# A change to a kernel

A Trainium2 kernel in Tile. Each change is traced through the code before it is run; then its result is given, and at the end why.

## The inputs

From the reference program:

~~~python
D_MODEL = 1024
BATCH = 1
SEQ = 1024
DEPTH = 1
GRID_W = 64
CTX_LEN = 256
D_HYENA = D_MODEL // 2
SHORT_CONV = 3
FILTER_BANDS = 16
FILTER_EMB = 1 + 2 * FILTER_BANDS
FILTER_ORDER = 64
DECAY_TARGET = 1e-2
FAST_DECAY_PCT = 0.3
SLOW_DECAY_PCT = 1.5
HEAD_DIM = 64
D_ATTN = D_MODEL // 2
N_HEADS = D_ATTN // HEAD_DIM
N_KV_HEADS = N_HEADS // 4
GQA_GROUP = N_HEADS // N_KV_HEADS
D_KV = N_KV_HEADS * HEAD_DIM
WINDOW = 128
BLOCK = 128
NB_SIDE = WINDOW // BLOCK
KEYS_PER_BLOCK = (2 * NB_SIDE + 1) * BLOCK
ROPE_BASE = 10000.0
NEG_INF = -1e30
N_BRANCHES = 2
IN_SPLITS = (3 * D_HYENA, 3 * D_HYENA + D_ATTN, 3 * D_HYENA + D_ATTN + D_KV, 3 * D_HYENA + D_ATTN + 2 * D_KV)
IN_COLS = IN_SPLITS[-1] + N_BRANCHES * D_MODEL
N_GROUPS = 4
EXPERTS_PER_GROUP = 4
N_EXPERTS = N_GROUPS * EXPERTS_PER_GROUP
TOP_K = 2
D_EXPERT = D_MODEL // 4
LN_EPS = 1e-5
DEEPNORM_ALPHA = (2.0 * DEPTH) ** 0.25
DEEPNORM_BETA = (8.0 * DEPTH) ** -0.25
~~~

The reference program's inputs, by name, type and shape:

~~~text
x: float32 [1, 1024, 1024]
c: float32 [1, 1024]
ctx: float32 [1, 256, 1024]
c_ctx: float32 [1024]
ada_w: float32 [1, 1024, 6144]
ada_b: float32 [1, 6144]
w_in: float32 [1, 1024, 4352]
hy_conv_w: float32 [1, 3, 1, 1536]
hy_conv_b: float32 [1, 1536]
hy_w1: float32 [1, 33, 64]
hy_b1: float32 [1, 64]
hy_w2: float32 [1, 64, 64]
hy_b2: float32 [1, 64]
hy_w3: float32 [1, 64, 64]
hy_b3: float32 [1, 64]
hy_w4: float32 [1, 64, 1024]
hy_freq: float32 [1, 64]
hy_bias: float32 [1, 512]
attn_sinks: float32 [1, 8]
w_branch_hy: float32 [1, 512, 1024]
w_branch_attn: float32 [1, 512, 1024]
w_out: float32 [1, 1024, 1024]
ln1_g: float32 [1, 1024]
ln1_b: float32 [1, 1024]
w_group: float32 [1, 1024, 4]
b_group: float32 [1, 4]
w_router: float32 [1, 1024, 16]
b_router: float32 [1, 16]
w_gate_e: float32 [1, 16, 1024, 256]
w_up_e: float32 [1, 16, 1024, 256]
w_down_e: float32 [1, 16, 256, 1024]
ln2_g: float32 [1, 1024]
ln2_b: float32 [1, 1024]
~~~

## The kernel

This version passes the check below. Parts that the changes do not touch are left out, as marked.

~~~python
import math
import numpy as np
from contextlib import ExitStack
import concourse.bass as bass
import concourse.tile as tile
from concourse import mybir
F32 = mybir.dt.float32
F32R = mybir.dt.float32r
BF16 = mybir.dt.bfloat16
I32 = mybir.dt.int32
AF = mybir.ActivationFunctionType
OP = mybir.AluOpType
AX = mybir.AxisListType.X
PSUM = bass.MemoryType.PSUM
DRAM = bass.MemoryType.DRAM
P = 128
# ... lines 17 to 19 left out
KD = 8
CTX = 256
DH = 512
NE = 16
DE = 256
# ... lines 25 to 30 stand in the diff
NEG = -1e30
PI = math.pi
# ... lines 33 to 49 left out
    C, S = np.cos(np.outer(t, th)), np.sin(np.outer(t, th))
# ... lines 51 to 62 left out
def _constants():
    f32 = np.float32
    c = {}
    fw = np.zeros((7, 128, 2, 3, 128), f32)
# ... lines 67 to 77 left out
    c["k_fw"], c["k_iv"] = fw.reshape(7, 128, 768), iv.reshape(7, 128, 1024)
    pf = np.zeros((128, 2, 2, 4, 128), f32)
    pi = np.zeros((128, 2, 2, 256), f32)
    for i, phi in enumerate((0, PI)):
        V, Vs, Ha, Hb, G = _packed(phi)
        for s, m in enumerate((V, Vs, Ha, Hb)):
            pf[:, i, 0, s], pf[:, i, 1, s] = _hl(m)
        G = G / 16
        pi[:, i, 0], pi[:, i, 1] = _hl(np.concatenate([G, G if i == 0 else -G], 1))
    c["k_pf"], c["k_pi"] = pf.reshape(128, 2048), pi.reshape(128, 1024)
    tt = np.linspace(0.0, 1.0, L).astype(f32)
    w = (f32(2.0 * PI) * np.arange(L, dtype=f32) / f32(L)).astype(f32)
    bands = np.linspace(1e-4, 15.0, 16).astype(f32)
    bw = (bands[None] * w[:, None]).astype(f32).astype(np.float64)
    z = np.concatenate([tt[:, None], np.cos(bw), -np.sin(bw)], 1).astype(f32)
# ... lines 93 to 99 stand in the diff
    ang = ang.astype(f32).astype(np.float64)
    pair = (np.arange(128) % 64) // 2
    sgn = np.where(np.arange(128) % 2 == 0, -1.0, 1.0)
    c["k_rope"] = np.stack([np.cos(ang).T[pair], np.sin(ang).T[pair] * sgn[:, None]], 1).astype(f32).reshape(128, 2048)
    q, kk = np.arange(128)[:, None], np.arange(128)[None]
    prev, nxt = np.where(kk >= q, 0.0, NEG), np.where(kk <= q, 0.0, NEG)
    z128 = np.zeros((128, 128))
    masks = np.concatenate([z128, z128, prev, z128, nxt, z128, z128, prev, z128, z128, z128, z128, z128, z128, nxt], 1)
    c["k_mask"] = masks.astype(f32)
    small = np.zeros((128, 128 + 128 + 16 + 4 + 16 + 16 + 3), f32)
# ... lines 110 to 120 left out
def _arrays(inp):
# ... lines 122 to 125 left out
    a["ada_w"] = g["ada_w"][0]
    col = lambda v: v.reshape(-1, 128).T
# ... lines 128 to 130 left out
    a["cols"] = np.concatenate(
        [np.stack([col(g["c"][0]), col(g["c_ctx"])], 2).reshape(128, 16), col(ab[:2048]),
         col(cw[0]), col(cw[1]), col(cw[2]), col(g["hy_conv_b"][0]), col(g["hy_bias"][0]),
         dup(g["hy_b1"][0]), dup(g["hy_b2"][0]), dup(g["hy_b3"][0]), dup(g["hy_freq"][0])], 1)
    a["rows"] = np.stack([g["ln1_g"][0], g["ln1_b"][0], g["ln2_g"][0], g["ln2_b"][0]])
    a["srow"] = np.concatenate([g["b_group"][0], g["b_router"][0], g["attn_sinks"][0]])[None]
    a["ada_b2"] = ab[2048:].reshape(4, 1, 1024)
    a["w_in"] = g["w_in"][0].reshape(8, 128, 34, 128).transpose(2, 1, 0, 3).reshape(34, 128, 1024)
    hw = np.zeros((128, 128 * 3 + 512), g["hy_w1"].dtype)
    w1 = g["hy_w1"][0]
    hw[:33, :64], hw[33:66, 64:128] = w1, w1
    for i, n in enumerate(("hy_w2", "hy_w3")):
        o = 128 * (i + 1)
        hw[:64, o:o + 64], hw[64:, o + 64:o + 128] = g[n][0], g[n][0]
    hw[:64, 384:], hw[64:, 384:] = g["hy_w4"][0][:, :512], g["hy_w4"][0][:, 512:]
    a["hyw"] = hw
    wb = np.concatenate([g["w_branch_hy"][0], g["w_branch_attn"][0]], 0)
    a["w_br"] = wb.reshape(8, 128, 8, 128).transpose(2, 1, 0, 3).reshape(8, 128, 1024)
    a["w_out"] = g["w_out"][0]
    wr = np.concatenate([g["w_group"][0], g["w_router"][0]], 1)
    a["w_rt"] = wr.reshape(8, 128, 20).transpose(1, 0, 2).reshape(128, 160)
    e4 = lambda w: w.reshape(NE, 8, 128, DE).transpose(0, 2, 1, 3)
    gu = np.stack([e4(g["w_gate_e"][0]), e4(g["w_up_e"][0])], 3)
    a["w_gu"] = gu.reshape(NE * 128, 8 * 512)
    a["w_dn"] = g["w_down_e"][0].reshape(NE, 2, 128, D).transpose(0, 2, 1, 3).reshape(NE * 128, 2 * D)
    return {k: np.ascontiguousarray(v) for k, v in a.items()}
def weave(*streams):
    st = [[g, float(n), 0] for g, n in streams]
    while st:
        st.sort(key=lambda s: s[2] / s[1])
        s = st[0]
        try:
            next(s[0])
            s[2] += 1
        except StopIteration:
            st.remove(s)
def run(g):
    for _ in g:
        pass
class K:
    def __init__(self, tc, A, out, dbg=None):
        self.tc, self.nc, self.A, self.out = tc, tc.nc, A, out
# ... lines 173 to 178 left out
        mm(ps, whi, xhi, start=first, stop=False)
        mm(ps, whi, xlo, start=False, stop=False)
        mm(ps, wlo, xhi, start=False, stop=last)
# ... lines 182 to 192 left out
    def build(self):
        tc, nc, A = self.tc, self.nc, self.A
        with ExitStack() as es:
            cst = es.enter_context(tc.tile_pool(name="cst", bufs=1, reuse_waits="tile"))
            self.dram = es.enter_context(tc.tile_pool(name="dram", bufs=1, space=DRAM, reuse_waits="tile"))
            self.sml = es.enter_context(tc.tile_pool(name="sml", bufs=4, reuse_waits="tile"))
# ... lines 199 to 203 left out
            cols = cst.tile([P, 16 + 16 + 48 + 4 + 4], F32, name="cols")
            nc.sync.dma_start(cols, A["cols"])
            self.cols = cols
# ... lines 207 to 215 left out
            self.onec = cst.tile([P, 1], F32, name="onec")
            nc.vector.memset(self.onec, 1.0)
            self.nrm = cst.tile([P, 4], F32, name="nrm")
            dt = lambda s, n: self.dram.tile(s, F32, name=n)
            self.d_gate = [dt([P, 1024], f"d_gate{i}") for i in range(16)]
# ... lines 221 to 227 stand in the diff
            self.d_ids = dt([NE * ROWS_E, 1], "d_ids")
            self.d_ov = self.dram.tile([NOV, 2], I32, name="d_ov")
            self.d_hy = [dt([P, 1024], f"d_hy{i}") for i in range(4)]
            self.d_row = dt([4, 1024], "d_row")
            with tc.tile_pool(name="hT", bufs=1, side="right", reuse_waits="tile") as hp:
                self.hT = [[hp.tile([P, 1024], F32R, name=f"hT{s}{k}") for k in range(KD)] for s in range(2)]
                cps = ExitStack()
                cp = cps.enter_context(tc.tile_pool(name="cT", bufs=1, side="right", reuse_waits="tile"))
                self.cT = [[cp.tile([P, 2, 256], F32R, name=f"cT{s}{k}") for k in range(4)] for s in range(2)]
# ... lines 237 to 245 stand in the diff
            self.phase_moe()
    def phase_start(self):
        tc, nc, A = self.tc, self.nc, self.A
        with ExitStack() as es:
# ... lines 250 to 255 stand in the diff
                nc.sync.dma_start(x, A["x"][t * P:(t + 1) * P])
                mu, rs = self.stats(sb, x, f"x{t}")
                n = sb.tile([P, 1024], F32, name=f"xn{t}", tag="xn", bufs=8)
                nc.vector.tensor_scalar(n, x, mu, rs, op0=OP.subtract, op1=OP.mult)
                xn.append(n)
            s2 = sb.tile([P, 8, 2], F32, name="s2", bufs=1)
            nc.scalar.activation(s2, cols[:, :16].rearrange("p (k c) -> p k c", c=2), AF.Silu)
            self.silc = self.sml.tile([P, 8], F32, name="silc", bufs=1)
            nc.vector.tensor_copy(self.silc, s2[:, :, 0])
            pm = ps.tile([P, 16, 2], F32, name="pm", bufs=1)
            for k in range(KD):
                w = sb.tile([P, 2048], F32, name=f"aw{k}", tag="aw", bufs=3)
                nc.sync.dma_start(w, A["ada_w"][k * P:(k + 1) * P, :2048])
                for j in range(16):
                    nc.tensor.matmul(pm[:, j], w[:, j * P:(j + 1) * P], s2[:, k], start=(k == 0 and j == 0),
                                     stop=(k == KD - 1), skip_group_check=True)
            ad = self.sml.tile([P, 16, 2], F32, name="ad", bufs=1)
            nc.vector.tensor_add(ad, pm, cols[:, 16:32].unsqueeze(2).to_broadcast([P, 16, 2]))
            nc.vector.tensor_scalar(ad[:, 8:], ad[:, 8:], 1.0, None, op0=OP.add)
            for g in range(2):
                for k in range(KD):
                    pt = ps.tile([P, 512], F32, name="pt")
                    for i in range(4):
# ... lines 279 to 285 stand in the diff
                nc.sync.dma_start(x, A["ctx"][t * P:(t + 1) * P])
                mu, rs = self.stats(sb, x, f"c{t}")
                n = sb.tile([P, 1024], F32, name=f"cn{t}", tag="xn", bufs=8)
                nc.vector.tensor_scalar(n, x, mu, rs, op0=OP.subtract, op1=OP.mult)
                cn.append(n)
            for k in range(4):
                pt = ps.tile([P, 512], F32, name="pt")
                for kk in range(2):
                    for i in range(2):
                        o = kk * 256 + i * P
                        nc.tensor.transpose(pt[:, o:o + P], cn[i][:, (2 * k + kk) * P:(2 * k + kk + 1) * P], self.ident)
                for kk in range(2):
                    self.mod_split(sb, pt[:, kk * 256:(kk + 1) * 256], ad, 2 * k + kk, 1,
                                   self.cT[0][k][:, kk], self.cT[1][k][:, kk])
    def mod_split(self, sb, pt, ad, k, c, hi, lo):
        nc = self.nc
        t = sb.tile([P, 512], F32, name="hm", tag="hm", bufs=3)
        t = t[:, :pt.shape[-1]]
# ... lines 304 to 319 stand in the diff
            for h in range(2):
                pt = ps.tile([P, 512], F32, name="pf", tag="pf")
                nc.tensor.matmul(pt, hw[:kk, l * P:(l + 1) * P], cur[:, h * 512:(h + 1) * 512], start=True, stop=True)
                nc.scalar.activation(arg[:, h * 512:(h + 1) * 512], pt, AF.Identity, bias=fb[:, l:l + 1], scale=fr)
            t = sb.tile([P, 1024], F32, name=f"tn{l}", tag="tn", bufs=1)
            nc.vector.tensor_scalar(t, arg, 1.0 / (2 * PI), MAGIC, op0=OP.mult, op1=OP.add)
            nc.vector.tensor_scalar(t, t, MAGIC, None, op0=OP.subtract)
            nc.vector.scalar_tensor_tensor(arg, t, -TWO_PI_HI, arg, op0=OP.mult, op1=OP.add)
            nc.vector.scalar_tensor_tensor(arg, t, -TWO_PI_LO, arg, op0=OP.mult, op1=OP.add)
            nc.vector.tensor_scalar(arg, arg, 3.1415925, -3.1415925, op0=OP.min, op1=OP.max)
# ... lines 330 to 369 stand in the diff
        self.split(hi, lo, raw)
        return hi, lo
    def proj(self, pp, w, cb, ctx=None):
        whi, wlo = w
        for g in range(2):
            ps = pp.tile([P, 512], F32, name="pj", tag="pj")
            for k in range(KD):
                self.mm3(ps, whi[:, k], wlo[:, k], self.hT[0][k][:, g * 512:(g + 1) * 512],
                         self.hT[1][k][:, g * 512:(g + 1) * 512], k == 0, k == KD - 1)
            cb(g, ps)
            yield
        if ctx is not None:
            ps = pp.tile([P, 512], F32, name="pjc", tag="pj")
            for k in range(KD):
                self.mm3(ps[:, :256], whi[:, k], wlo[:, k], self.cT[0][k // 2][:, k % 2], self.cT[1][k // 2][:, k % 2],
                         k == 0, k == KD - 1)
            ctx(ps[:, :256])
            yield
    def att_tiles(self, at):
# ... lines 389 to 395 stand in the diff
            sb = es.enter_context(tc.tile_pool(name="qk_sb", bufs=1, reuse_waits="tile"))
            pp = es.enter_context(tc.tile_pool(name="qk_ps", bufs=3, space=PSUM, reuse_waits="tile"))
# ... lines 398 to 407 left out
            run(self.proj(pp, self.load_w(A["w_in"][16], "k"),
                          lambda g, ps: nc.scalar.activation(kb[:, g * 512:(g + 1) * 512], ps, AF.Copy),
                          lambda ps: nc.scalar.activation(kb[:, 1024:], ps, AF.Copy)))
            rotate(kb)
            for v in range(2):
                for o in range(2):
                    src = kb[v * 64:(v + 1) * 64]
                    own, hi, lo = slice(v * 64, v * 64 + 64), self.kk[0][v], self.kk[1][v]
                    dst = own if o == 0 else slice(64 - v * 64, 128 - v * 64)
                    nc.scalar.activation(hi[dst], src, AF.Copy)
                    nc.vector.tensor_sub(lo[dst], src, hi[own].bitcast(F32))
            vb = sb.tile([P, 1280], F32, name="vb", tag="kvb")
            run(self.proj(pp, self.load_w(A["w_in"][17], "v"),
                          lambda g, ps: nc.scalar.activation(vb[:, g * 512:(g + 1) * 512], ps, AF.Copy),
                          lambda ps: nc.scalar.activation(vb[:, 1024:], ps, AF.Copy)))
            for t0 in range(0, 10, 4):
                n = min(4, 10 - t0)
                pt = pp.tile([P, 4, 2, 64], F32, name="vtp", tag="pt", bufs=2)
                for i in range(n):
                    nc.tensor.transpose(pt[:, i].rearrange("p v c -> p (v c)"), vb[:, (t0 + i) * P:(t0 + i + 1) * P],
                                        self.ident)
# ... lines 429 to 435 stand in the diff
                rotate(qb)
                for v in range(2):
                    own, oth = slice(v * 64, v * 64 + 64), slice(64 - v * 64, 128 - v * 64)
                    q = self.qs[2 * c + v]
# ... lines 440 to 511 stand in the diff
            W = min(n + 2, 8) * P - k0
            kv = c // 2
            sp = pp.tile([P, 1536], F32, name="sp", tag="sp", bufs=1)
            for a in range(2):
                win = sp[:, 512 - W:512] if a == 0 else sp[:, 1024:1024 + W]
                ctx = sp[:, 512:768] if a == 0 else sp[:, 768:1024]
                q = self.qs[2 * c + a][:, n * P:(n + 1) * P]
# ... lines 519 to 526 stand in the diff
                src = sp[:, 512 - W:768] if a == 0 else sp[:, 768:1024 + W]
                if a == 0:
# ... lines 529 to 531 left out
                nc.vector.tensor_tensor_reduce(p[:, a, :T], src, mk[:, o:o + T], 1.0, self.sink[:, h0 + a:h0 + a + 1],
                                               OP.add, OP.max, m[:, a:a + 1])
            nc.vector.tensor_scalar(m[:, 2:4], m[:, 0:2], -1.0, None, op0=OP.mult)
            nc.vector.tensor_sub(m[:, 4:6], self.sink[:, h0:h0 + 2], m[:, 0:2])
            for a in range(2):
                nc.scalar.activation(p[:, a, :T], p[:, a, :T], AF.Exp, bias=m[:, 2 + a:3 + a], accum_out=m[:, 6 + a:7 + a])
            nc.scalar.activation(m[:, 4:6], m[:, 4:6], AF.Exp)
            nc.vector.tensor_add(m[:, 6:8], m[:, 6:8], m[:, 4:6])
            nc.vector.reciprocal(m[:, 6:8], m[:, 6:8])
            for a in range(2):
                nc.gpsimd.tensor_scalar(p[:, a, :T], p[:, a, :T], m[:, 6 + a:7 + a], None, op0=OP.mult)
            st[i] = (p, k0, W)
        def values(i):
# ... lines 545 to 549 left out
            po = pp.tile([P, 256], F32, name="po", tag="po", bufs=1)
            first = True
            for j0 in range(0, len(ch), 2):
                g = ch[j0:j0 + 2]
                pt = pp.tile([P, 512], F32, name="pt", tag="pt", bufs=2)
                for i2, cc in enumerate(g):
                    for a in range(2):
                        o = i2 * 256 + a * P
                        nc.tensor.transpose(pt[:, o:o + P], p[:, a, cc[a]:cc[a] + P], self.ident)
# ... lines 559 to 561 left out
                nc.scalar.activation(th[:, :N], pt[:, :N], AF.Copy)
                nc.vector.tensor_sub(tl[:, :N], pt[:, :N], th[:, :N].bitcast(F32))
                for i2, cc in enumerate(g):
                    for x in (th, tl):
# ... lines 566 to 580 stand in the diff
            yield
            if i > 0:
                values(i - 1)
            yield
# ... lines 585 to 601 stand in the diff
        stt = nc.vector.scalar_tensor_tensor
        def pair(z, n):
            h, l = R2(n + "h"), R2(n + "l")
            self.split(h, l, z)
            return h, l
        def tree_c(T):
            AB, ab, cn = T8("AB"), T4("ab"), T2("cn")
            add(AB[:, :4], T[:, :4], T[:, 4:])
            sub(AB[:, 4:], T[:, :4], T[:, 4:])
            add(ab[:, :2], AB[:, 0:2], AB[:, 2:4])
            sub(ab[:, 2:], AB[:, 0:2], AB[:, 2:4])
            add(cn[:, 0], ab[:, 0], ab[:, 1])
            sub(cn[:, 1], ab[:, 0], ab[:, 1])
            m = T2("m")
# ... lines 616 to 650 left out
        def load_g(i):
            G = sb.tile([P, 2, 2, 256], F32R, name=f"G{i}", tag="G", bufs=2)
# ... lines 653 to 666 left out
        def inv(i, Y):
            G = load_g(i)
            h, l = Y
            ps = pp.tile([P, 2, 256], F32, name="inv", tag="iv", bufs=2)
            for c in range(2):
                cs = slice(c * P, (c + 1) * P)
# ... lines 673 to 675 left out
        def combine(pl, mi, w):
            nd, m, e = T4("nd"), T2("cm"), T2("ce")
            mf, ef = m.rearrange("p a b -> p (a b)"), e.rearrange("p a b -> p (a b)")
            copy(m, mi, AF.Copy)
            n2 = nd.rearrange("p (h c) x -> p h c x", h=2)
            add(n2[:, 0], pl, m)
            sub(m, pl, m)
            mv, ev = (x.rearrange("p c (r t) -> p c r t", r=2) for x in (m, e))
            copy(ev[:, :, 0], mv[:, :, 1], AF.Copy, scale=math.sin(w))
# ... lines 685 to 691 stand in the diff
            V = T8("V")
            for t in range(0, 8, 2):
                ps = bank("vt")
                for i in range(2):
                    for c in range(2):
                        o = (t + i) * P
                        nc.tensor.transpose(ps[:, i, c * P:(c + 1) * P],
# ... lines 699 to 706 stand in the diff
            nB = []
            for i in range(2):
                Y = leaf(4 + i, lv[i], lh[i])
                yield
                nB.append(inv(4 + i, Y))
                yield
# ... lines 713 to 719 stand in the diff
            hh, hl = pair(lh[3], "zh")
            vh, vl = pair(lv[3], "zv")
            Yd = T2("Yd")
            for i in range(2):
                ps = bank("pk")
                for s in range(2):
                    self.mm3(ps[:, s], PF[:, i, 0, 2 + s], PF[:, i, 1, 2 + s], hh[:, i], hl[:, i], True, True)
                H = T2("H")
                copy(H, ps, AF.Copy)
                ps = bank("pk")
                for s in range(2):
                    self.mm3(ps[:, s], PF[:, i, 0, s], PF[:, i, 1, s], vh[:, i], vl[:, i], True, True)
                t = T2("t1")
                mul(t, ps, H)
# ... lines 734 to 738 left out
            for c in range(2):
                cs = slice(c * P, (c + 1) * P)
                for i in range(2):
                    self.mm3(c256[:, c], Yh[:, i, cs], Yl[:, i, cs], PG[:, i, 0], PG[:, i, 1], i == 0, i == 1)
            m, c512 = T2("cm"), T4("c512")
            copy(m, n256, AF.Copy)
            add(c512[:, 0:2], c256, m)
            sub(c512[:, 2:4], c256, m)
            yield
            cy = T8("cy")
            nBv = nB.rearrange("p (h c) (r t) -> p h c r t", h=2, r=2)
            for J, op in ((0, add), (1, sub)):
                for j in range(2):
# ... lines 752 to 759 stand in the diff
            N = []
            for s in range(2):
                zh, zv = tree_n2(Hn, s), tree_n2(V, s)
                pm = []
                for i in range(2):
                    Y = leaf(2 * s + i, zv[i], zh[i])
                    yield
                    pm.append(inv(2 * s + i, Y))
                    yield
                N.append(combine(pm[0], pm[1], PI / 8 if s == 0 else 5 * PI / 8))
            d, ff = T4("d"), T4("ff")
            sub(d, N[0], N[1])
            add(N[0], N[0], N[1])
            dv = d.rearrange("p (h c) (r t) -> p h c r t", h=2, r=2)
            fv = ff.rearrange("p (R c) (h t) -> p R c h t", R=2, h=2)
# ... lines 775 to 781 stand in the diff
                add(o, cy[:, 4 * R:4 * R + 2].rearrange("p c (h t) -> p c h t", h=2), pr(lo[:, :, :, R]))
                stt(y[:, :, R * 512 + 256:R * 512 + 512], ff[:, 2 * R:2 * R + 2], S, cy[:, 4 * R + 2:4 * R + 4],
                    op0=OP.mult, op1=OP.add)
            yield
            for c in range(2):
                g = 2 * f + c
                v, x0 = T4("v2"), T4("x0")
                v, x0 = (a.rearrange("p a b -> p (a b)") for a in (v, x0))
                nc.sync.dma_start(v, self.d_v[g])
                nc.sync.dma_start(x0, self.d_x0[g])
# ... lines 792 to 798 stand in the diff
        with tc.tile_pool(name="mg", bufs=1, side="right", reuse_waits="tile") as mp:
            mg = [[mp.tile([P, 1024], F32R, name=f"mg{s}{k}") for k in range(8)] for s in range(2)]
            with ExitStack() as es:
                self.wpools(es)
                sb = es.enter_context(tc.tile_pool(name="m_sb", bufs=2, reuse_waits="tile"))
                pp = es.enter_context(tc.tile_pool(name="m_ps", bufs=2, space=PSUM, reuse_waits="tile"))
                yb = [[sb.tile([P, 1024], F32R, name=f"yb{s}{k}", bufs=1) for k in range(8)] for s in range(2)]
                for k in (4, 5, 6, 7, 0, 1, 2, 3):
                    r = sb.tile([P, 1024], F32, name="yr", tag="yr")
                    nc.sync.dma_start(r, self.d_hy[k] if k < 4 else self.d_at[k - 4])
                    self.split(yb[0][k], yb[1][k], r)
                for j in range(8):
                    w = self.load_w(A["w_br"][j], f"b{j}")
# ... lines 812 to 817 left out
                    for h in range(2):
                        hs = slice(h * 512, (h + 1) * 512)
# ... lines 820 to 835 left out
    def phase_out(self, mg):
        tc, nc, A = self.tc, self.nc, self.A
# ... lines 838 to 842 left out
        with ExitStack() as es:
            wo_p = es.enter_context(tc.tile_pool(name="wo", bufs=1, reuse_waits="tile"))
            sb = es.enter_context(tc.tile_pool(name="o_sb", bufs=2, reuse_waits="tile"))
            pp = es.enter_context(tc.tile_pool(name="o_ps", bufs=2, space=PSUM, reuse_waits="tile"))
# ... lines 847 to 856 left out
            wr = wo_p.tile([P, 8, 20], F32, name="wr")
# ... lines 858 to 863 left out
            for t in range(NT):
# ... lines 865 to 867 left out
                for h in range(2):
                    hs = slice(h * 512, (h + 1) * 512)
                    ps = pp.tile([P, 512], F32, name="po", tag="po", bufs=3)
# ... lines 871 to 876 left out
                x1 = sb.tile([P, 1024], F32, name="x1", tag="x1")
# ... lines 878 to 886 left out
                for q in range(2):
                    pt = pp.tile([P, 4, P], F32, name="pt", tag="pt", bufs=2)
# ... lines 889 to 902 left out
    def route(self, pp, lg, t0, t1):
        nc, sml = self.nc, self.sml
        G = t1 - t0
# ... lines 906 to 927 left out
        pr, ig = new([G, 4, 4]), new([G, 4])
# ... lines 929 to 968 left out
    def plan_rest(self, sb, pp):
# ... lines 970 to 974 left out
        fb = sb.tile([P, 1], BF16, name="ovf", bufs=1)
# ... lines 976 to 983 left out
        at = sb.tile([P, 1], I32, name="ova", bufs=1)
# ... lines 985 to 1003 left out
    def rest(self, g2):
        tc, nc, A = self.tc, self.nc, self.A
        ds = bass.ds
        n = nc.values_load(self.nov[0:1, 0:1], min_val=0, max_val=16)
        with ExitStack() as es:
            sb = es.enter_context(tc.tile_pool(name="v_sb", bufs=1))
            pp = es.enter_context(tc.tile_pool(name="v_ps", bufs=1, space=PSUM))
            with tc.For_i(0, n) as i:
# ... lines 1012 to 1023 left out
                pt = pp.tile([P, 8, P], F32, name="vpt")
# ... lines 1025 to 1039 left out
                for h in range(2):
                    hs = slice(h * 512, (h + 1) * 512)
# ... lines 1042 to 1047 left out
    def phase_moe(self):
        tc, nc, A = self.tc, self.nc, self.A
        es0 = ExitStack()
        g2 = self.brow(es0.enter_context(tc.tile_pool(name="g2", bufs=1)), self.d_row[3], "g2")
        with ExitStack() as es:
            sb = es.enter_context(tc.tile_pool(name="e_sb", bufs=2, reuse_waits="tile"))
            pp = es.enter_context(tc.tile_pool(name="e_ps", bufs=2, space=PSUM, reuse_waits="tile"))
# ... lines 1055 to 1063 left out
            for e in range(NE):
                raw = []
# ... lines 1066 to 1078 left out
    def expert(self, pp, sb, toki, idi, w, g2):
# ... lines 1080 to 1089 left out
        for k in range(4):
            pt = pp.tile([P, 2, 256], F32, name="pt", tag="pt", bufs=2)
# ... lines 1092 to 1108 left out
        hh = sb.tile([P, 2, 256], F32R, name="hh", tag="hh")
        hl = sb.tile([P, 2, 256], F32R, name="hl", tag="hl")
        self.split(hh, hl, sg)
        for s in range(2):
            y = sb.tile([P, 1024], F32, name="y", tag="y", bufs=3)
            for h in range(2):
                hs = slice(h * 512, (h + 1) * 512)
                ps = pp.tile([P, 512], F32, name="py", tag="py", bufs=2)
# ... lines 1117 to 1122 left out
    def final(self):
        tc, nc, A = self.tc, self.nc, self.A
        stt = nc.vector.scalar_tensor_tensor
        with ExitStack() as es:
            sb = es.enter_context(tc.tile_pool(name="f_sb", bufs=2, reuse_waits="tile"))
            lg_ = self.brow(sb, A["rows"][2], "l2g")
            lb_ = self.brow(sb, A["rows"][3], "l2b")
            for t in range(NT):
                x1 = sb.tile([P, 1024], F32, name="x1", bufs=8)
# ... lines 1132 to 1150 left out
    A = {n: nc.dram_tensor(n, a.shape, mybir.dt.from_np(a.dtype), kind="ExternalInput").ap() for n, a in arrays.items()}
# ... lines 1152 to 1156 left out
~~~

## The check

Each version is built for the chip and then run in the instruction-level simulator with its race detector on. The run must end, and the outputs must be finite and agree with the reference within bounds. A version can fail by a data race, a semaphore race, a deadlock, NaN or inf, wrong values, a read of memory that it has not written, or a refusal by the build. The simulator fills memory that was never written with NaN and refuses most reads of bytes that still belong to an earlier tile. Tile gives a tile its slot at its first write; tiles of one tag take their slots in the order in which the code first writes them, while other ready work may be reordered; a deadlock over slots is found when the kernel is built.

## Change 1, to the kernel above

~~~diff
--- before.py
+++ after.py
@@ -25,6 +25,7 @@
 CAP = 256
 ROWS_E = 1024
 PAD_ID = 2048
+NG_A = 6
 NOV = 96
 LN_EPS = 1e-5
 ALPHA = 2.0 ** 0.25
@@ -93,7 +94,8 @@
     c["k_z"] = np.concatenate([z.T, z[::-1].T], 0).astype(f32)
     deltas = np.abs(np.linspace(math.log(1e-2) / 1.5, math.log(1e-2) / 0.3, DH).astype(f32))
     dec = np.exp(-(tt[:, None] * deltas[None]).astype(f32).astype(np.float64)).astype(f32)
-    c["k_dec"] = np.stack([dec, dec[::-1]], 0).reshape(2, 8, 128, DH).transpose(1, 2, 0, 3).reshape(8, 128, 2 * DH)
+    dec = np.stack([dec, dec[::-1]], 0).reshape(2, 8, 128, 2, 256)
+    c["k_dec"] = dec.transpose(1, 3, 2, 0, 4).reshape(8, 2, 128, 512)
     pos = np.arange(L)
     inv = (f32(10000.0) ** (-np.arange(0, 32, 2, dtype=f32) / f32(32))).astype(f32)
     ang = np.concatenate([(pos // 64).astype(f32)[:, None] * inv, (pos % 64).astype(f32)[:, None] * inv], 1)
@@ -221,7 +223,7 @@
             self.d_v = [dt([P, 1024], f"d_v{i}") for i in range(4)]
             self.d_x0 = [dt([P, 1024], f"d_x0{i}") for i in range(4)]
             self.d_at = [dt([P, 1024], f"d_at{i}") for i in range(4)]
-            self.d_h = [[dt([P, 8 * 256], f"d_h{i}{j}") for j in range(2)] for i in range(2)]
+            self.d_hd = dt([P, 1024], "d_hd")
             self.d_x1 = [dt([P, 1024], f"d_x1{i}") for i in range(8)]
             self.d_h2 = dt([L, D], "d_h2")
             self.d_y = dt([2 * L, D], "d_y")
@@ -237,9 +239,7 @@
                 self.phase_start()
                 with tc.tile_pool(name="att", bufs=1, reuse_waits="tile") as at:
                     self.att_tiles(at)
-                    self.phase_qkv()
-                    cps.close()
-                    self.phase_u()
+                    self.phase_qkv(cps)
                     self.phase_att()
                 self.phase_hyena()
             self.phase_merge()
@@ -250,6 +250,7 @@
             sb = es.enter_context(tc.tile_pool(name="st_sb", bufs=2, reuse_waits="tile"))
             ps = es.enter_context(tc.tile_pool(name="st_ps", bufs=2, space=PSUM, reuse_waits="tile"))
             cols = self.cols
+            self.filter_mlp(sb, ps)
             xn = []
             for t in range(NT):
                 x = sb.tile([P, 1024], F32, name=f"x{t}", tag="x", bufs=3)
@@ -279,7 +280,6 @@
                         nc.tensor.transpose(pt[:, i * P:(i + 1) * P], xn[4 * g + i][:, k * P:(k + 1) * P], self.ident)
                     self.mod_split(sb, pt, ad, k, 0, self.hT[0][k][:, g * 512:(g + 1) * 512],
                                    self.hT[1][k][:, g * 512:(g + 1) * 512])
-            self.filter_time(sb, ps)
             cn = []
             for t in range(2):
                 x = sb.tile([P, 1024], F32, name=f"cx{t}", tag="x", bufs=3)
@@ -304,16 +304,15 @@
         nc.scalar.activation(t, pt, AF.Identity, bias=ad[:, k, c:c + 1], scale=ad[:, 8 + k, c:c + 1])
         nc.vector.tensor_copy(hi, t)
         nc.vector.tensor_sub(lo, t, hi.bitcast(F32))
-    def filter_time(self, sb, ps):
+    def filter_mlp(self, sb, ps):
         nc, A, cols = self.nc, self.A, self.cols
         z = sb.tile([66, 1024], F32, name="z", bufs=1)
-        nc.sync.dma_start(z, A["k_z"])
-        hw = sb.tile([P, 896], F32, name="hw", bufs=1)
-        nc.sync.dma_start(hw, A["hyw"])
-        o = 16 + 16 + 36 + 12 + 4
-        fr = cols[:, o + 3:o + 4]
+        nc.scalar.dma_start(z, A["k_z"])
+        hw = sb.tile([P, 384], F32, name="hw", bufs=1)
+        nc.scalar.dma_start(hw, A["hyw"][:, :384])
+        fr = cols[:, 87:88]
         fb = sb.tile([P, 3], F32, name="fb", bufs=1)
-        nc.vector.tensor_scalar(fb, cols[:, o:o + 3], fr, None, op0=OP.mult)
+        nc.vector.tensor_scalar(fb, cols[:, 84:87], fr, None, op0=OP.mult)
         cur, kk = z, 66
         for l in range(3):
             arg = sb.tile([P, 1024], F32, name=f"arg{l}", tag="arg", bufs=1)
@@ -330,40 +329,13 @@
             cur = sb.tile([P, 1024], F32, name=f"hd{l}", tag="hd", bufs=1)
             nc.scalar.activation(cur, arg, AF.Sin)
             kk = P
-        acc = sb.tile([P, 512], F32, name="acc", bufs=1)
-        for j in range(8):
-            dec = sb.tile([P, 2, 512], F32, name="dec", bufs=2)
-            nc.sync.dma_start(dec, A["k_dec"][j].rearrange("p (s c) -> p s c", s=2))
-            f = sb.tile([P, 2, 512], F32, name="fw", bufs=2)
-            sq = sb.tile([P, 2, 512], F32, name="sq", bufs=1)
-            for s in range(2):
-                pt = ps.tile([P, 512], F32, name="pf", tag="pf")
-                nc.tensor.matmul(pt, cur[s * 64:(s + 1) * 64, j * P:(j + 1) * P], hw[s * 64:(s + 1) * 64, 384:],
-                                 start=True, stop=True)
-                nc.vector.tensor_mul(f[:, s], pt, dec[:, s])
-                nc.scalar.activation(sq[:, s], f[:, s], AF.Square)
-            hh = sb.tile([P, 2, 512], F32, name="hh", bufs=1)
-            nc.vector.tensor_add(hh[:, 0], f[:, 0], f[:, 1])
-            nc.vector.tensor_sub(hh[:, 1], f[:, 0], f[:, 1])
-            for i in range(2):
-                for c in range(2):
-                    nc.gpsimd.dma_start(self.d_h[i][c][:, j * 256:(j + 1) * 256], hh[:, i, c * 256:(c + 1) * 256])
-            if j == 0:
-                nc.gpsimd.tensor_tensor(acc, sq[:, 0], sq[:, 1], op=OP.add)
-            else:
-                nc.gpsimd.tensor_tensor(acc, acc, sq[:, 0], op=OP.add)
-                nc.gpsimd.tensor_tensor(acc, acc, sq[:, 1], op=OP.add)
-        pn = ps.tile([P, 4], F32, name="pn", bufs=1)
-        for c in range(4):
-            nc.tensor.matmul(pn[:, c:c + 1], acc[:, c * P:(c + 1) * P], self.onec, start=True, stop=True)
-        nc.vector.tensor_scalar(self.nrm, pn, 1e-6, None, op0=OP.add)
-        nc.scalar.activation(self.nrm, self.nrm, AF.Sqrt)
-        nc.vector.reciprocal(self.nrm, self.nrm)
-    def wpools(self, es):
+        nc.sync.dma_start(self.d_hd, cur)
+    def wpools(self, es, wr_bufs=2):
+        self.wr_bufs = wr_bufs
         self.wp = es.enter_context(self.tc.tile_pool(name="wp", bufs=2, reuse_waits="tile"))
     def load_w(self, src, nm):
         nc = self.nc
-        raw = self.wp.tile([P, 8, P], F32, name="wr" + nm, tag="wr")
+        raw = self.wp.tile([P, 8, P], F32, name="wr" + nm, tag="wr", bufs=self.wr_bufs)
         nc.sync.dma_start(raw, src.rearrange("p (k c) -> p k c", k=8))
         hi = self.wp.tile([P, 8, P], F32R, name="wh" + nm, tag="wh")
         lo = self.wp.tile([P, 8, P], F32R, name="wl" + nm, tag="wl")
@@ -389,7 +361,7 @@
         self.kk = [[at.tile([P, 1280], F32R, name=f"kk{s}{v}") for v in range(2)] for s in range(2)]
         self.vst = at.tile([P, 10, 2, P], F32R, name="vst")
         self.qs = [at.tile([P, 1024], F32R, name=f"qs{h}") for h in range(8)]
-    def phase_qkv(self):
+    def phase_qkv(self, cps):
         tc, nc, A = self.tc, self.nc, self.A
         with ExitStack() as es:
             self.wpools(es)
@@ -429,7 +401,10 @@
                 hi, lo = self.vst[:, t0:t0 + n, :, :64], self.vst[:, t0:t0 + n, :, 64:]
                 nc.scalar.activation(hi, pt[:, :n], AF.Copy)
                 nc.vector.tensor_sub(lo, pt[:, :n], hi.bitcast(F32))
+            cps.close()
+            ap = es.enter_context(tc.tile_pool(name="ad2", bufs=1, side="right", reuse_waits="tile"))
             for c in range(4):
+                self.mod_row(ap, pp, c)
                 qb = sb.tile([P, 1024], F32, name=f"qb{c}", tag="qb", bufs=2)
                 run(self.proj(pp, self.load_w(A["w_in"][12 + c], f"q{c}"),
                               lambda g, ps: nc.scalar.activation(qb[:, g * 512:(g + 1) * 512], ps, AF.Copy)))
@@ -440,72 +415,68 @@
                     nc.scalar.activation(q[own], qb[own], AF.Copy, scale=0.125)
                     nc.vector.scalar_tensor_tensor(q[oth], qb[own], 0.125, q[own].bitcast(F32), op0=OP.mult,
                                                    op1=OP.subtract)
-    def phase_u(self):
-        tc, nc, A, cols = self.tc, self.nc, self.A, self.cols
-        with ExitStack() as es:
-            self.wpools(es)
-            sb = es.enter_context(tc.tile_pool(name="u_sb", bufs=2, reuse_waits="tile"))
-            pp = es.enter_context(tc.tile_pool(name="u_ps", bufs=3, space=PSUM, reuse_waits="tile"))
-            def conv(j, tag, bufs):
-                u = sb.tile([P, 1026], F32, name=f"u{j}", tag="u", bufs=2)
-                o = sb.tile([P, 1024], F32, name=f"o{j}", tag=tag, bufs=bufs)
-                nc.gpsimd.memset(u[:, 0:1], 0.0)
-                nc.gpsimd.memset(u[:, 1025:1026], 0.0)
-                w = [cols[:, 32 + 12 * i + j:33 + 12 * i + j] for i in range(4)]
-                def cb(g, ps):
-                    nc.scalar.activation(u[:, 1 + g * 512:1 + (g + 1) * 512], ps, AF.Copy)
-                    nc.scalar.activation(o[:, g * 512:(g + 1) * 512], ps, AF.Identity, bias=w[3], scale=w[1])
-                run(self.proj(pp, self.load_w(A["w_in"][j], f"u{j}"), cb))
-                nc.vector.scalar_tensor_tensor(o, u[:, 0:1024], w[0], o, op0=OP.mult, op1=OP.add)
-                nc.vector.scalar_tensor_tensor(o, u[:, 2:1026], w[2], o, op0=OP.mult, op1=OP.add)
-                return o
-            for c in range(4):
-                x1 = conv(4 + c, "x1", 1)
-                v = conv(8 + c, "vv", 2)
-                nc.vector.tensor_mul(v, v, x1)
-                nc.gpsimd.dma_start(self.d_v[c], v)
-                x0 = conv(c, "vv", 2)
-                nc.gpsimd.dma_start(self.d_x0[c], x0)
-            pr = es.enter_context(tc.tile_pool(name="ad_ps", bufs=2, space=PSUM, reuse_waits="tile"))
-            for i in range(4):
-                acc = sb.tile([P, 1024], F32, name=f"ac{i}", tag="ac", bufs=1)
-                nc.gpsimd.memset(acc, 0.0)
-                nc.sync.dma_start(acc[0:1], A["ada_b2"][i])
-                for k in range(KD):
-                    w = sb.tile([P, 1024], F32, name="aw2", tag="aw2", bufs=3)
-                    nc.sync.dma_start(w, A["ada_w"][k * P:(k + 1) * P, 2048 + i * 1024:3072 + i * 1024])
-                    nc.vector.scalar_tensor_tensor(acc, w, self.silc[:, k:k + 1], acc, op0=OP.mult, op1=OP.add)
-                row = sb.tile([1, 1024], F32, name=f"row{i}", tag="row", bufs=1)
-                for h in range(2):
-                    p1 = pr.tile([1, 512], F32, name="p1")
-                    nc.tensor.matmul(p1, self.onec, acc[:, h * 512:(h + 1) * 512], start=True, stop=True)
-                    nc.scalar.activation(row[:, h * 512:(h + 1) * 512], p1, AF.Identity, bias=1.0 if i == 2 else 0.0)
-                nc.gpsimd.dma_start(self.d_row[i:i + 1], row)
+    def mod_row(self, sb, pp, i):
+        nc, A = self.nc, self.A
+        acc = sb.tile([P, 1024], F32, name=f"ac{i}", tag="ac")
+        nc.gpsimd.memset(acc, 0.0)
+        nc.sync.dma_start(acc[0:1], A["ada_b2"][i])
+        for k in range(KD):
+            w = sb.tile([P, 1024], F32, name="aw2", tag="aw2", bufs=2)
+            nc.sync.dma_start(w, A["ada_w"][k * P:(k + 1) * P, 2048 + i * 1024:3072 + i * 1024])
+            nc.vector.scalar_tensor_tensor(acc, w, self.silc[:, k:k + 1], acc, op0=OP.mult, op1=OP.add)
+        for h in range(2):
+            hs = slice(h * 512, (h + 1) * 512)
+            row = sb.tile([1, 512], F32, name=f"row{i}", tag="row")
+            p1 = pp.tile([1, 512], F32, name="p1", tag="p1", bufs=1)
+            nc.tensor.matmul(p1, self.onec, acc[:, hs], start=True, stop=True)
+            nc.scalar.activation(row, p1, AF.Identity, bias=1.0 if i == 2 else 0.0)
+            nc.sync.dma_start(self.d_row[i:i + 1, hs], row)
+    def conv_all(self, pp, sb):
+        nc, A, cols = self.nc, self.A, self.cols
+        def conv(j):
+            u = sb.tile([P, 1026], F32, name=f"u{j}", tag="u", bufs=1)
+            o = sb.tile([P, 1024], F32, name=f"o{j}", tag="o", bufs=3)
+            nc.gpsimd.memset(u[:, 0:1], 0.0)
+            nc.gpsimd.memset(u[:, 1025:1026], 0.0)
+            w = [cols[:, 32 + 12 * i + j:33 + 12 * i + j] for i in range(4)]
+            def cb(g, ps):
+                nc.scalar.activation(u[:, 1 + g * 512:1 + (g + 1) * 512], ps, AF.Copy)
+                nc.scalar.activation(o[:, g * 512:(g + 1) * 512], ps, AF.Identity, bias=w[3], scale=w[1])
+            yield from self.proj(pp, self.load_w(A["w_in"][j], f"u{j}"), cb)
+            nc.vector.scalar_tensor_tensor(o, u[:, 0:1024], w[0], o, op0=OP.mult, op1=OP.add)
+            nc.vector.scalar_tensor_tensor(o, u[:, 2:1026], w[2], o, op0=OP.mult, op1=OP.add)
+            return o
+        for c in range(4):
+            x1 = yield from conv(4 + c)
+            v = yield from conv(8 + c)
+            nc.vector.tensor_mul(v, v, x1)
+            nc.sync.dma_start(self.d_v[c], v)
+            x0 = yield from conv(c)
+            nc.sync.dma_start(self.d_x0[c], x0)
     def gates(self, pp, sb, js):
         nc = self.nc
         for j in js:
             def cb(g, ps, j=j):
                 o = sb.tile([P, 512], F32, name="go", tag="go", bufs=2)
                 nc.scalar.activation(o, ps, AF.Copy)
-                nc.gpsimd.dma_start(self.d_gate[j][:, g * 512:(g + 1) * 512], o)
+                nc.sync.dma_start(self.d_gate[j][:, g * 512:(g + 1) * 512], o)
             w = self.load_w(self.A["w_in"][18 + j], f"g{j}")
             yield from self.proj(pp, w, cb)
     def phase_att(self):
         tc, nc, A = self.tc, self.nc, self.A
         with ExitStack() as es:
-            self.wpools(es)
+            self.wpools(es, 1)
             sb = es.enter_context(tc.tile_pool(name="at_sb", bufs=2, reuse_waits="tile"))
             pp = es.enter_context(tc.tile_pool(name="at_ps", bufs=2, space=PSUM, reuse_waits="tile"))
             mk = sb.tile([P, 1920], BF16, name="mk", bufs=1)
-            for i in range(2):
-                mf = sb.tile([P, 960], F32, name="mf", tag="mf", bufs=1)
-                nc.sync.dma_start(mf, A["k_mask"][:, i * 960:(i + 1) * 960])
-                nc.vector.tensor_copy(mk[:, i * 960:(i + 1) * 960], mf)
-            weave((self.attend(pp, sb, mk), 65), (self.gates(pp, sb, range(8)), 16))
+            nc.gpsimd.dma_start(mk, A["k_mask"])
+            def fill():
+                yield from self.conv_all(pp, sb)
+                yield from self.gates(pp, sb, range(NG_A))
+            weave((self.attend(pp, sb, mk), 66), (fill(), 24 + 2 * NG_A))
     def attend(self, pp, sb, mk):
         nc = self.nc
         st = {}
-        y = {}
         def scores(i):
             c, n = divmod(i, 8)
             k0 = max(n - 1, 0) * P
@@ -519,8 +490,8 @@
                 for dst, src in ((win, slice(k0, k0 + W)), (ctx, slice(1024, 1280))):
                     for s in range(2):
                         nc.tensor.matmul(dst, q, self.kk[s][kv][:, src], start=(s == 0), stop=(s == 1))
-            p = sb.tile([P, 2, 640], F32, name="p", tag="p", bufs=2)
-            m = sb.tile([P, 8], F32, name="m", tag="m", bufs=2)
+            p = sb.tile([P, 2, 640], F32, name="p", tag="p", bufs=3)
+            m = sb.tile([P, 8], F32, name="m", tag="m", bufs=4)
             T = W + 256
             h0 = 2 * c
             for a in range(2):
@@ -566,15 +537,12 @@
                         last = j0 + i2 == len(ch) - 1 and x is tl
                         nc.tensor.matmul(po, self.vst[:, cc[2], kv], x[:, i2 * 256:(i2 + 1) * 256], start=first, stop=last)
                         first = False
-            if n == 0:
-                y[c] = sb.tile([P, 1024], F32, name=f"y{c}", tag="y", bufs=2)
+            y = sb.tile([P, P], F32, name="y", tag="y", bufs=2)
             t = sb.tile([64, 256], F32, name="yt", tag="yt", bufs=2)
             nc.scalar.activation(t, po[64:128], AF.Copy)
             for a in range(2):
-                nc.vector.tensor_add(y[c][a * 64:(a + 1) * 64, n * P:(n + 1) * P], po[:64, a * P:(a + 1) * P],
-                                     t[:, a * P:(a + 1) * P])
-            if n == 7:
-                nc.gpsimd.dma_start(self.d_at[c], y[c])
+                nc.vector.tensor_add(y[a * 64:(a + 1) * 64], po[:64, a * P:(a + 1) * P], t[:, a * P:(a + 1) * P])
+            nc.sync.dma_start(self.d_at[c][:, n * P:(n + 1) * P], y)
         for i in range(33):
             if i < 32:
                 scores(i)
@@ -585,17 +553,17 @@
     def phase_hyena(self):
         tc, nc = self.tc, self.nc
         with ExitStack() as es:
-            self.wpools(es)
+            self.wpools(es, 1)
             sb = es.enter_context(tc.tile_pool(name="hy_sb", bufs=2, reuse_waits="tile"))
             pp = es.enter_context(tc.tile_pool(name="hy_ps", bufs=2, space=PSUM, reuse_waits="tile"))
-            weave((self.hyena(pp, sb), 60), (self.gates(pp, sb, range(8, 16)), 16))
+            weave((self.hyena(pp, sb), 78), (self.gates(pp, sb, range(NG_A, 16)), 32 - 2 * NG_A))
     def hyena(self, pp, sb):
         nc, A = self.nc, self.A
-        T8 = lambda n: sb.tile([P, 8, 256], F32, name=n, tag="P8", bufs=4)
+        T8 = lambda n: sb.tile([P, 8, 256], F32, name=n, tag="P8", bufs=5)
         T4 = lambda n: sb.tile([P, 4, 256], F32, name=n, tag="P4", bufs=6)
-        T2 = lambda n: sb.tile([P, 2, 256], F32, name=n, tag="P2", bufs=6)
+        T2 = lambda n: sb.tile([P, 2, 256], F32, name=n, tag="P2", bufs=7)
         T1 = lambda n: sb.tile([P, 256], F32, name=n, tag="P1", bufs=2)
-        R2 = lambda n: sb.tile([P, 2, 256], F32R, name=n, tag="R2", bufs=6)
+        R2 = lambda n: sb.tile([P, 2, 256], F32R, name=n, tag="R2", bufs=8)
         bank = lambda n: pp.tile([P, 2, 256], F32, name=n, tag="fw", bufs=3)
         S = math.sqrt(0.5)
         add, sub, mul, copy = nc.vector.tensor_add, nc.vector.tensor_sub, nc.vector.tensor_mul, nc.scalar.activation
@@ -685,7 +653,37 @@
             copy(ev[:, :, 1], mv[:, :, 0], AF.Copy, scale=-math.sin(w))
             stt(n2[:, 1], m, math.cos(w), e, op0=OP.mult, op1=OP.add)
             return nd
+        hd = sb.tile([P, 1024], F32, name="hd", tag="P4", bufs=6)
+        nc.sync.dma_start(hd, self.d_hd)
+        w4 = sb.tile([P, 512], F32, name="w4", bufs=1)
+        nc.sync.dma_start(w4, A["hyw"][:, 384:])
         for f in range(2):
+            Hp, Hn = T8("Hp"), T8("Hn")
+            acc = sb.tile([P, 2, 256], F32, name="acc", tag="acc", bufs=1)
+            for j in range(8):
+                dec, sq = T2("dec"), T2("sq")
+                nc.sync.dma_start(dec.rearrange("p a b -> p (a b)"), A["k_dec"][j, f])
+                ps = bank("fi")
+                for s in range(2):
+                    nc.tensor.matmul(ps[:, s], hd[s * 64:(s + 1) * 64, j * P:(j + 1) * P],
+                                     w4[s * 64:(s + 1) * 64, f * 256:(f + 1) * 256], start=True, stop=True)
+                mul(dec, ps, dec)
+                copy(sq, dec, AF.Square)
+                add(Hp[:, j], dec[:, 0], dec[:, 1])
+                sub(Hn[:, j], dec[:, 0], dec[:, 1])
+                if j == 0:
+                    nc.gpsimd.tensor_copy(acc, sq)
+                else:
+                    nc.gpsimd.tensor_tensor(acc, acc, sq, op=OP.add)
+                yield
+            pn = pp.tile([P, 2], F32, name="pn", tag="fw", bufs=3)
+            for c in range(2):
+                for s in range(2):
+                    nc.tensor.matmul(pn[:, c:c + 1], acc[:, s, c * P:(c + 1) * P], self.onec, start=(s == 0), stop=(s == 1))
+            nrm = self.nrm[:, 2 * f:2 * f + 2]
+            nc.vector.tensor_scalar(nrm, pn, 1e-6, None, op0=OP.add)
+            copy(nrm, nrm, AF.Sqrt)
+            nc.vector.reciprocal(nrm, nrm)
             vp = [T4(f"vp{c}") for c in range(2)]
             for c in range(2):
                 nc.sync.dma_start(vp[c].rearrange("p a b -> p (a b)"), self.d_v[2 * f + c])
@@ -699,8 +697,6 @@
                                             vp[c].rearrange("p a b -> p (a b)")[:, o:o + P], self.ident)
                 copy(V[:, t:t + 2], ps, AF.Copy)
             yield
-            Hp = T8("Hp")
-            nc.sync.dma_start(Hp.rearrange("p a b -> p (a b)"), self.d_h[0][f])
             lh = tree_c(Hp)
             lv = tree_c(V)
             yield
@@ -713,7 +709,7 @@
             nB = combine(nB[0], nB[1], PI / 4)
             Y = leaf(6, lv[2], lh[2])
             yield
-            PF = sb.tile([P, 2, 2, 4, P], F32R, name="PF", tag="P8", bufs=4)
+            PF = sb.tile([P, 2, 2, 4, P], F32R, name="PF", tag="P8", bufs=5)
             nc.gpsimd.dma_start(PF.rearrange("p a b c d -> p (a b c d)"), A["k_pf"])
             PG = sb.tile([P, 2, 2, 256], F32R, name="PG", tag="P4", bufs=6)
             nc.gpsimd.dma_start(PG.rearrange("p a b c -> p (a b c)"), A["k_pi"])
@@ -752,8 +748,6 @@
                     o = cy[:, 4 * J + 2 * j:4 * J + 2 * j + 2].rearrange("p c (h t) -> p c h t", h=2)
                     x = c512[:, 2 * j:2 * j + 2].rearrange("p c (h t) -> p c h t", h=2)
                     op(o, x, nBv[:, :, :, j].rearrange("p h c t -> p c h t"))
-            Hn = T8("Hn")
-            nc.sync.dma_start(Hn.rearrange("p a b -> p (a b)"), self.d_h[1][f])
             tree_n1(Hn)
             tree_n1(V)
             yield
@@ -775,7 +769,7 @@
             pr = lambda x: x.rearrange("p h c t -> p c h t")
             add(fv[:, 0], pr(dv[:, :, :, 0]), pr(dv[:, :, :, 1]))
             sub(fv[:, 1], pr(dv[:, :, :, 1]), pr(dv[:, :, :, 0]))
-            y = sb.tile([P, 2, 1024], F32, name="yhy", tag="P8", bufs=4)
+            y = sb.tile([P, 2, 1024], F32, name="yhy", tag="P8", bufs=5)
             lo = N[0].rearrange("p (h c) (r t) -> p h c r t", h=2, r=2)
             for R in range(2):
                 o = y[:, :, R * 512:R * 512 + 256].rearrange("p c (h t) -> p c h t", h=2)
@@ -792,7 +786,7 @@
                 copy(v, v, AF.Copy, scale=self.cols[:, 80 + g:81 + g])
                 stt(y[:, c], y[:, c], self.nrm[:, g:g + 1], v, op0=OP.mult, op1=OP.add)
                 mul(y[:, c], y[:, c], x0)
-                nc.gpsimd.dma_start(self.d_hy[g], y[:, c])
+                nc.sync.dma_start(self.d_hy[g], y[:, c])
             yield
     def phase_merge(self):
         tc, nc, A = self.tc, self.nc, self.A
~~~

### Trace

**1. The hunks, in order.**
- `NG_A = 6`: gates 0–5 are woven with attention, gates 6–15 with hyena.
- `k_dec` is re-laid as (8, 2, 128, 512).
- The `d_h` tiles go; `d_hd` [128,1024] is added.
- `phase_u` is removed and `cps` is passed to `phase_qkv`.
- `filter_mlp` is called at the top of `phase_start`, and the `filter_time` call is removed.
- `filter_mlp`: loads move to the scalar queue, `hw` has 384 columns, the column indices are literal.
- The filter tail is replaced by a store of `cur` to `d_hd`; `wr_bufs` is added for tag `wr`.
- `phase_qkv`: `cps.close()`, new pool `ad2`, `mod_row` per `c`, PSUM tag `p1`.
- `mod_row` and `conv_all` replace `phase_u` (tags `u` 1, `o` 3); the gate stores move to sync.
- `phase_att`: `wr` has 1 buffer, `mk` comes by a gpsimd cast DMA, new weave.
- `attend`: `p` 3, `m` 4, `y` becomes [128,128] and is stored per block.
- `phase_hyena`: P8 5, P2 7, R2 8, new weave counts.
- `hyena`: `hd` (tag P4), `w4`, and the filter loop writing `Hp`, `Hn`, `acc`, `pn`, `nrm` through PSUM tag `fw`.
- The loads of `Hp` and `Hn` are removed; `PF` and `yhy` get 5 buffers; the `d_hy` store moves to sync.

**2. Host layout and indices.** The stack has axes (s, j, p, f, x), and `transpose(1, 3, 2, 0, 4)` gives (j, f, p, s, x). `A["k_dec"][j, f]` is therefore [128, 512] with s outer, which matches `dec[:, s]`.

The old `o` is 16+16+36+12+4 = 84, so `fb` reads 84:87 and `fr` reads 87:88, the same columns as before. `hw[:kk, l*P:(l+1)*P]` ends at column 384 for l = 2, inside the smaller tile. `w4` holds the old columns 384 to 896, and f = 1 takes 256:512 of it. The indices agree.

**3. First writers of moved reads.**
- `d_hd` is written in `phase_start` and read in `hyena`.
- `silc` is written in `phase_start`, before `mod_row`.
- `d_v` and `d_x0` are written in `phase_att`, whose weave runs to exhaustion before `phase_hyena`.
- `nrm[:, 2f:2f+2]` is written at the top of trip f and read as `nrm[:, g:g+1]` with g = 2f+c at its end.
- `y` gets both halves, a = 0 and a = 1, before its store. Trip n = 7 writes columns 896:1024 of `d_at[c]`.
- `range(6)` and `range(6, 16)` cover all 16 `d_gate` tiles.

Each of these reads has a writer under the same name.

**4. `phase_qkv`.** Is `cT` read after `cps.close()`? The q projections call `proj` with no `ctx`, so it is not. On the right side `cT` is the top pool when it closes, and `ad2` takes its place. `ad2` holds `ac` 4 KiB, `aw2` 8 KiB and `row` 2 KiB, 14 KiB against the 16 KiB that `cT` held. PSUM is `pj` 3, `pt` 2 and `p1` 1, six printed banks. The body of `rotate` is left out.

In `mod_row` the memset, the DMA into `acc[0:1]` and the eight accumulations all act on one tile, and Tile orders them.

**5. `phase_att`.** The PSUM tags are `sp` 3 banks, `po` 1, `pt` 2 and `pj` 2, eight as before, since `conv_all` uses only `pj`.

The cast f32→bf16 into `mk` is issued from GpSimd. The Trainium skill, "DMA: Bandwidth & Descriptors", assigns casting DMAs to that queue.

Slots of `o`: `x1`, `v` and `x0` fill three. The next `x1` needs the first slot, whose last reader `mul(v, v, x1)` comes earlier in the code. Tag `u` has one slot, and both reads of it precede the next memset. No cycle forms here. The SBUF total cannot be formed, because lines of the phase are left out.

**6. The filter matmuls in `hyena`.** `ps = bank("fi")` is [128, 2, 256] fp32, which is 2048 bytes per partition, one bank. For j = 0, f = 0:
- s = 0 writes `ps[:, 0]` (bytes 0–1023) from `hd[0:64, 0:128]` and `w4[0:64, 0:256]`.
- s = 1 writes `ps[:, 1]` (bytes 1024–2047) from `hd[64:128, 0:128]` and `w4[64:128, 0:256]`.

The Trainium skill, "TensorE: Matmul & The Clock Gate", states that the row of the tile position follows the operands' start partition, and that matmuls in distinct row groups run concurrently. These two start at partitions 0 and 64, so they are different row tiles. Both write all 128 output partitions, so they meet in every quadrant of the bank.

Does anything separate them? They are neighbours on TensorE with no `yield` between them. Their columns are disjoint, so no data dependency links them. Tile gives two TensorE instructions queue order only, which does not suffice across row tiles.

The Trainium skill, "PSUM — Partial Sum Buffer", states that different row tiles cannot access one bank at the same time and that software must synchronise them. It records error 1004 for such writes at four or more columns, and these have 256.

The removed code allocated `pt = ps.tile([P, 512], ..., tag="pf")` inside `for s in range(2)`, one tile per row tile. That separation went with the removed block. The conflict appears at j = 0 and again at every j through 7, for both f.

The values alone would survive: the second `start=True` clears bits and not data, and neither half accumulates afterwards.

**7. `pn`.** The group for c = 0 (s = 0 with start, then s = 1) closes before the start of c = 1. All operands begin at partition 0. The sum of both halves of `acc` over the partitions equals the old norm, so this place is sound.

**8. P4 slots with `hd` resident.** `hd` is 4096 bytes, the size of a T4 tile. It is read at f = 1, j = 7, so it holds one of six P4 slots through all of f = 0, and five remain.

In the N loop `N[0]` and `N[1]` are live, then `d` and `ff`, which makes four, plus `hd` is five. `v2` and `x0` come after `d` is released. Near `c512`, the live tiles `nB`, `PG`, `c512` and `hd` make four, plus whatever the trees hold. `tree_n2`, `leaf` and part of `tree_c` are left out, so no cycle follows from the printed lines.

**9. P8 slots.** `Hn` is now live from the top of the trip, and the count rises from 4 to 5 to match. `Hp`, `Hn`, `V` and two `AB` tiles make five. `PF` and `cy` need earlier tiles to be released, as before with one fewer live tile. SBUF grows by 8 + 2 + 4 + 2 + 2 KiB less 4 KiB for `wr`, 14 KiB in all. The total is not formable from the printed lines.

**10. Weighing.** The printed lines show one fault that is present on every schedule: two adjacent matmuls from row tiles 0 and 64 write the single bank of `ps`, with only queue order between them. A slot deadlock on P4, or a lack of SBUF, would be met earlier, at build, but both depend on lines that are left out and neither is shown. The forecast is a PSUM bank conflict at the first trip of the filter loop in `hyena`.

Verdict before the run: it fails with a data race (chance of passing: 14 in 100).

### Result

The version failed with a data race.

~~~text
PsumBankConflict: PSUM bank conflict (core 0): PE WRITE(fi_4525) and the earlier PE WRITE(fi_4525) both use PSUM bank 0, partitions 0-31, and nothing orders them: the earlier instruction is PE instruction #2305 and engine PE is only synchronized with PE instructions through #2296. PSUM collision: two Tensor Engine matmuls from different row tiles (stationary operands at SBUF partitions 0 and 64, tiling mode 64x128) write the same PSUM bank quadrant (partitions 0-127 and 0-127) without ordering. The PE array runs different row tiles of one tiling mode concurrently; on trn2 this is NRT error 1004 (PSUM_COLLISION) at 4 or more fp32 columns per matmul and silently wrong sums at 1-2 columns.
Prior Instruction I-4526 :  PE Matmult wait:S[DMAHW2_49]>=304 out=[dt.float32@fi_4525_set:[[512, 128], [1, 256]]] in=[dt.float32@w4_4517_set:[[512, 64], [1, 256]], dt.float32@hd_4515_set:[[1024, 64], [1, 128]]] start_tensor_calc=True stop_tensor_calc=True tile_size=(64, 128) tile_position=(0, 0) 
Current Instruction I-4527 :  PE Matmult out=[dt.float32@fi_4525_set+256:[[512, 128], [1, 256]]] in=[dt.float32@w4_4517_set+32768:[[512, 64], [1, 256]], dt.float32@hd_4515_set+65536:[[1024, 64], [1, 128]]] start_tensor_calc=True stop_tensor_calc=True tile_size=(64, 128) tile_position=(64, 0)  update:S[PE_49]+=10
~~~

## Trying a fix

Step 6 found this fault. `fi_4525` is its `bank("fi")` tile; I-4526 and I-4527 are the `s = 0` and `s = 1` matmuls, stationary operands at partitions 0 and 64. Each row tile needs its own PSUM tile, as in the removed block.

~~~diff
--- before.py
+++ after.py
@@ -664,9 +664,9 @@
                 dec, sq = T2("dec"), T2("sq")
                 nc.sync.dma_start(dec.rearrange("p a b -> p (a b)"), A["k_dec"][j, f])
-                ps = bank("fi")
                 for s in range(2):
-                    nc.tensor.matmul(ps[:, s], hd[s * 64:(s + 1) * 64, j * P:(j + 1) * P],
+                    ps = bank("fi")
+                    nc.tensor.matmul(ps[:, 0], hd[s * 64:(s + 1) * 64, j * P:(j + 1) * P],
                                      w4[s * 64:(s + 1) * 64, f * 256:(f + 1) * 256], start=True, stop=True)
-                mul(dec, ps, dec)
+                    mul(dec[:, s], ps[:, 0], dec[:, s])
                 copy(sq, dec, AF.Square)
                 add(Hp[:, j], dec[:, 0], dec[:, 1])
~~~

Two live tiles never share a bank, and a reused `fw` slot waits for the multiply that read it, itself after the earlier matmul. Tag `fw` stays at three banks; each tile is drained by its own `mul`, so no slot cycle arises. Each half of `dec` is written once before `sq` reads it. The remaining risk is a later fault in code the first run never reached, which the trace did not find. Chance of passing: 84 in 100.

The patched version passed the check.

The pass bears out the cause in step 6 and the forecast's slot argument, though the patched version was not run on a chip. The patch cures the fault: the two matmuls stay and may still overlap. It gives up the single `mul(dec, ps, dec)` and half of each bank. The forecast's "written once" is false: the load from `A["k_dec"][j, f]` writes each half of `dec` before the multiply does. No other printed place needs mending.

## Why change 1 failed

The rule is the one that step 6 takes from the PSUM page: different row tiles of one tiling mode may not write one bank × quadrant at the same time, even in disjoint columns, and software must keep them apart. Before the change, `pt` was allocated inside `for s in range(2)`, so each row tile had its own bank. A chip would be harmed: the page gives error 1004 at four or more columns.

The trace in hindsight. Step 6 decided it.

Steps 4, 5, 8 and 9 rested partly on left-out lines (`rotate`, the SBUF totals, `leaf`, `tree_n2`). The results settle those doubts: the failing version built and ran as far as the conflict, so there was no slot deadlock on P4 or P8 and no lack of SBUF. The patched version keeps those tags and buffer counts, and passed. The remark in step 6 that the values alone "would survive" covers only the written-bits; it does not tell what colliding 256-column writes leave on a chip. The trace named no second fault, and the patched run met none.

To carry over. When two matmuls write one PSUM bank, as after a change that packs separate PSUM tiles into one, check the start partitions of their operands. If they differ (0 and 64 here), the two matmuls have one tiling mode (64x128 here) and the outputs share a quadrant, queue order and disjoint columns do not separate the writes.
